# A change to a kernel

A Trainium2 kernel in raw Bass. Each change is traced through the code before it is run; then its result is given, and at the end why.

## The inputs

From the reference program:

~~~python
D_MODEL = 1024
BATCH = 1
SEQ = 512
DEPTH = 2
DEC_BATCH = 8
DEC_SEQ = 8
PAST_LEN = 2048
PAGE_SIZE = 128
N_EVEN = (DEPTH + 1) // 2
N_ODD = DEPTH // 2
ALPHA = (2 * DEPTH) ** 0.25
BETA = (8 * DEPTH) ** -0.25
LN_EPS = 1e-5
RMS_EPS = 1e-6
F32 = jnp.float32
A_WIDTH = D_MODEL // 2
POOL_WINDOWS = (2, 4, 8, 16)
A_GROUPS = len(POOL_WINDOWS)
A_GROUP_DIM = A_WIDTH // A_GROUPS
POOL_BUF = max(POOL_WINDOWS) - 1
B_WIDTH = D_MODEL // 2
B_HEADS = 4
B_HEAD_DIM = B_WIDTH // B_HEADS
CHUNK = 128
EVEN_IN = A_WIDTH + 2 * B_WIDTH
C_WIDTH = D_MODEL // 2
C_HEAD_DIM = 64
C_HEADS = C_WIDTH // C_HEAD_DIM
C_DECAY_LORA = 64
C_ICLR_LORA = 64
C_GATE_LORA = 128
C_COLS = 3 * C_WIDTH + C_DECAY_LORA + C_ICLR_LORA + C_GATE_LORA
RWKV_GN_EPS = 64e-5
D_HEADS = 8
D_NOPE = 64
D_ROPE = 32
D_VDIM = 64
Q_LORA = 256
KV_LORA = 128
D_WIDTH = D_HEADS * D_VDIM
D_COLS = Q_LORA + KV_LORA + D_ROPE
ODD_IN = C_COLS + D_COLS
MLA_SCALE = (D_NOPE + D_ROPE) ** -0.5
ROPE_BASE = 10000.0
~~~

The reference program's inputs, by name, type and shape:

~~~text
x_prompt: float32 [1, 512, 1024]
x_sample: float32 [8, 8, 1024]
state_pool_buf: float32 [1, 8, 15, 512]
state_rwkv: float32 [1, 8, 8, 64, 64]
state_shift: float32 [1, 8, 1, 1792]
cache_ckv: float32 [1, 160, 128, 128]
cache_kpe: float32 [1, 160, 128, 32]
page_table: int32 [8, 16]
ln_g: float32 [2, 2, 1024]
ln_b: float32 [2, 2, 1024]
w_in_even: float32 [1, 1024, 1536]
pool_w: float32 [1, 4, 128, 128]
pool_scale: float32 [1, 512]
sgu_ln_g: float32 [1, 512]
sgu_ln_b: float32 [1, 512]
sgu_w: float32 [1, 4, 128, 128]
sgu_b: float32 [1, 4, 128]
w_out_even: float32 [1, 1024, 1024]
w_in_odd: float32 [1, 1024, 2208]
rwkv_mu: float32 [1, 1792]
rwkv_w0: float32 [1, 512]
rwkv_w2: float32 [1, 64, 512]
rwkv_a0: float32 [1, 512]
rwkv_a2: float32 [1, 64, 512]
rwkv_g2: float32 [1, 128, 512]
rwkv_kk: float32 [1, 512]
rwkv_ka: float32 [1, 512]
rwkv_rk: float32 [1, 512]
rwkv_gn_g: float32 [1, 512]
rwkv_gn_b: float32 [1, 512]
mla_gq: float32 [1, 256]
mla_gkv: float32 [1, 128]
mla_wuq: float32 [1, 256, 768]
mla_wuk: float32 [1, 8, 128, 64]
mla_wuv: float32 [1, 8, 128, 64]
w_out_odd: float32 [1, 1024, 1024]
w_router: float32 [1024, 16]
router_bias: float32 [16]
w_gate: float32 [2, 16, 1024, 256]
w_up: float32 [2, 16, 1024, 256]
w_down: float32 [2, 16, 256, 1024]
~~~

## The kernel

This version passes the check below. Parts that the changes do not touch are left out, as marked.

~~~python
from contextlib import ExitStack
import numpy as np
import concourse.bass as bass
from concourse import mybir
ALU = mybir.AluOpType
ACT = mybir.ActivationFunctionType
AX = mybir.AxisListType
F32 = mybir.dt.float32
P = 128
D_MODEL = 1024
KC = D_MODEL // P
SEQ = 512
DEC_B, DEC_T = 8, 8
NS = DEC_B * DEC_T
T = SEQ + NS
ROWS = [P] * (SEQ // P) + [NS]
NT = len(ROWS)
SPLITS = [(0, SEQ), (SEQ, NS)]
# ... lines 19 to 29 left out
Q_LORA, KV_LORA, D_ROPE, D_NOPE = 256, 128, 32, 64
# ... lines 31 to 34 left out
PAST = 2048
PAGE = 128
NPG = PAST // PAGE
N_EXP, EPG, NG = 16, 4, 4
D_EXP = 256
# ... lines 40 to 42 left out
NBANK = 8
BIG = 1e30
SLOT = 2048
NSLOT = 5
def constant_table():
    cols = {}
    parts = []
    at = 0
    def put(name, a):
        nonlocal at
        full = np.zeros((P, a.shape[1]), np.float32)
        full[:a.shape[0]] = a
        cols[name] = (at, a.shape[1])
        at += a.shape[1]
        parts.append(full)
    i = np.arange(P)[:, None]
    t = np.arange(P)[None, :]
    chunk = i // CH == t // CH
    sub = i // SUB == t // SUB
    put("ident", np.eye(P))
    put("lane", i % D_ROPE * 1.0)
    put("mNd", sub & (i < t))
    put("mNo", chunk & ~sub & (i < t))
    put("mG2", chunk & (i < t))
    put("mG3", -1.0 * (chunk & (i <= t)))
    put("mG4", chunk & (i <= t))
    put("mMd", sub & (i > t))
# ... lines 70 to 75 stand in the diff
    put("sNd", same & (i < t))
    put("sG3", -1.0 * (same & (i <= t)))
    put("sG4", same & (i <= t))
    put("sMd", same & (i > t))
    put("scum", np.concatenate([same & (i <= t), same & (i < t)], 1))
    put("ofbatch", i // DEC_T == np.arange(DEC_B)[None, :])
    q = np.arange(NS)[:, None] % DEC_T
    b, k = np.arange(DEC_B)[None, :, None], np.arange(NS)[None, None, :]
    seen = (k // DEC_T == b) & (k % DEC_T <= q[:, :, None])
    put("negS", np.where(seen, 0.0, -BIG).reshape(NS, -1))
    corr = np.ones((P, HB, 16))
    for g, w in enumerate(WINDOWS):
        corr[:, g] = (w / np.minimum(w, np.arange(16) + 1.0))[None]
    put("corr", corr.reshape(P, -1))
    put("iota", np.tile(np.arange(N_EXP) - float(N_EXP), (P, 1)))
    put("headof", (np.arange(P)[:, None] // HD == np.arange(P)[None, :] // HD) * 1.0)
    pos = np.concatenate([np.arange(SEQ), PAST + np.tile(np.arange(DEC_T), DEC_B)]).astype(np.float32)
    half = D_ROPE // 2
# ... lines 94 to 103 left out
CONST, CCOL = constant_table()
LAYERS = 2
JOBS = {}
N_JOBS = 0
def reserve(name, n=1):
    global N_JOBS
    JOBS[name] = (N_JOBS, n)
    N_JOBS += n
# ... lines 112 to 116 left out
for layer in range(LAYERS):
    L = f"{layer}."
# ... lines 119 to 123 left out
    else:
# ... lines 125 to 143 left out
        for u in range(N_ATT + LAG):
            if u < N_ATT:
                if u % 4 == 0:
                    reserve(f"q{u // 4}", 4)
                reserve(f"S{u}")
            if u >= LAG:
                reserve(f"PT{u - LAG}")
                reserve(f"O{u - LAG}")
                if (u - LAG) % 4 == 3:
                    reserve(f"yd{(u - LAG) // 4}")
        for b in range(DEC_B + 1):
            if b < DEC_B:
                reserve(f"Sb{b}", 5)
            if b > 0:
                reserve(f"PTb{b - 1}", 3)
                reserve(f"Ob{b - 1}")
        reserve("ydS")
# ... lines 161 to 175 stand in the diff
    BLOCKS.append((key, last_job))
for n in range(6):
    block(("ein", n), job("au", 4 * n + 3) if n < 4 else job("v", NT - 1))
for layer in range(LAYERS):
    if layer == 1:
        for n in range(9):
            block(("oin", n), job("c", 4 * n + 3) if n < 7 else job("dtok", NT - 1))
        for n in range(NSLOT):
            block(("scratch", n), job("ydS"))
# ... lines 185 to 192 stand in the diff
def columns(spec):
    at, out = 0, {}
    for name, n in spec:
        out[name] = (at, n)
        at += n
    return out, at
# ... lines 199 to 203 left out
def pack(spec, width, parts):
    out = np.zeros((P, width), np.float32)
    for name, a in parts.items():
        at, n = spec[name]
        out[:a.shape[0], at:at + n] = np.asarray(a).reshape(a.shape[0], n)
    return out
def lay_out(i):
    f = lambda name: np.asarray(i[name])
    rep = lambda a: np.broadcast_to(a.reshape(1, -1), (P, a.size))
    colsof = lambda a: a.reshape(-1, P).T
    def chunks(w):
        return w.reshape(-1, P, w.shape[1]).transpose(1, 0, 2)
    stream = np.zeros((len(LOADED), P, SLOT), np.float32)
    for r, n in enumerate(LOADED):
        kind, *rest = BLOCKS[n][0]
        if kind in ("ein", "oin"):
            w = chunks(f("w_in_even" if kind == "ein" else "w_in_odd")[0][:, 256 * rest[0]:256 * rest[0] + 256])
            stream[r].reshape(P, KC, 256)[:, :, 0:w.shape[2]] = w
# ... lines 222 to 227 stand in the diff
    xp = f("x_prompt")[0]
    x = np.zeros((P, NT, D_MODEL), np.float32)
    x[:, 0:4] = xp.reshape(4, P, D_MODEL).transpose(1, 0, 2)
    x[0:NS, 4] = xs
    xT = np.concatenate([xp, xs]).T.reshape(KC, P, T).transpose(1, 0, 2).reshape(P, -1)
# ... lines 233 to 236 left out
    for b in range(DEC_B):
        q = slice(DEC_T * b, DEC_T * b + DEC_T)
# ... lines 239 to 243 left out
    buf = f("state_pool_buf")[0].reshape(DEC_B, POOL_BUF, HB, P).transpose(3, 2, 0, 1).reshape(P, -1)
# ... lines 245 to 273 left out
def lay_back(o):
# ... lines 275 to 283 left out
    return (prompt(o["x"]), sample(o["x"]), pool_p, pool_s, o["sgu"].reshape(1, DEC_B, DEC_T, 512), st_p, st_s,
            sh[0:1].reshape(1, 1, 1, C_COLS), sh[1:].reshape(1, DEC_B, 1, C_COLS),
            prompt(o["ckv"])[None], sample(o["ckv"])[None], prompt(o["kpe"])[None], sample(o["kpe"])[None])
def program(nc, A, outs, upto=99):
    ctx = ExitStack()
    with ctx:
        def sb(name, cols, rows=P):
            return ctx.enter_context(nc.sbuf_tensor(name, [rows, cols], F32))
        def sem(name):
            return ctx.enter_context(nc.semaphore(name))
        banks = [ctx.enter_context(nc.psum_tensor(f"bank{b}", [P, 512], F32)) for b in range(NBANK)]
        const = sb("const", CONST.shape[1])
        x_t = sb("x", NT * D_MODEL)
        acc_t = sb("acc", NT * D_MODEL)
        xT_t = sb("xT", KC * T)
        cat_t = sb("cat", KC * T)
        ring = sb("ring", NSLOT * SLOT)
# ... lines 301 to 307 stand in the diff
            v = t[:, at:at + n]
            names = "abcd"[:len(shape)]
            if len(shape) > 1:
                v = v.rearrange(f"p ({' '.join(names)}) -> p {' '.join(names)}", **dict(zip(names, shape)))
            return v
        x = view(x_t, 0, NT, D_MODEL)
        acc = view(acc_t, 0, NT, D_MODEL)
        xT = view(xT_t, 0, KC, T)
        cat = view(cat_t, 0, KC, T)
        def c(name, rows=P):
            at, n = CCOL[name]
            return const[0:rows, at:at + n]
        def slot(n, *shape):
            return view(ring, (n % NSLOT) * SLOT, *shape)
        ident = c("ident")
# ... lines 323 to 326 left out
        filled = [sem(f"filled{b}") for b in range(NBANK)]
        emptied = [sem(f"emptied{b}") for b in range(NBANK)]
        slot_loaded = [sem(f"slot_loaded{s}") for s in range(NSLOT)]
# ... lines 330 to 345 left out
        ln_scaled = sem("ln_scaled")
        ln_done = sem("ln_done")
        stored = sem("stored")
        pooled_ready = sem("pooled_ready")
        vn_var = sem("vn_var")
# ... lines 351 to 356 stand in the diff
        kpe_rows = sem("kpe_rows")
        mla_loaded = sem("mla_loaded")
        page_loaded = [sem(f"page_loaded{i}") for i in range(2)]
        kpe_loaded = [sem(f"kpe_loaded{i}") for i in range(2)]
        pc_begun = sem("pc_begun")
# ... lines 362 to 384 left out
        def bank(n, *shape):
            b = banks[n % NBANK]
            if not shape:
                return b[:, :]
            m = int(np.prod(shape))
            names = "abcd"[:len(shape)]
            v = b[:, 0:m]
            if len(shape) > 1:
                v = v.rearrange(f"p ({' '.join(names)}) -> p {' '.join(names)}", **dict(zip(names, shape)))
            return v
        def claim(pe, n):
            if n >= NBANK:
                pe.wait_ge(emptied[n % NBANK], n // NBANK)
        def done(ins, n):
            ins.then_inc(filled[n % NBANK], 1)
        def take(eng, n):
            eng.wait_ge(filled[n % NBANK], n // NBANK + 1)
        def give(ins, n):
            ins.then_inc(emptied[n % NBANK], 1)
        def landed(eng, first, count):
            for n in range(max(first, first + count - NBANK), first + count):
# ... lines 406 to 411 stand in the diff
            pe.wait_ge(slot_loaded[n % NSLOT], 16 * loads)
            return n
        def stepper(eng, s):
            count = [0]
            def step(ins):
                count[0] += 1
                ins.then_inc(s, 1)
                eng.wait_ge(s, count[0])
            return step
        uT = view(work, 0, HB, T)
        aP = view(work, 2304, HB, 16 + SEQ)
        aS = view(work, 2304 + 2112, HB, DEC_B, POOL_BUF + DEC_T)
        o = 2304 + 2112 + 736
        vn = view(work, o, NT, A_W)
        o += NT * A_W
        sumP = view(work, o, 2, 16 + SEQ)
        o += 2 * (16 + SEQ)
        sumS = view(work, o, 2, DEC_B, POOL_BUF + DEC_T)
        o += 2 * DEC_B * (POOL_BUF + DEC_T)
        even = work[:, o:o + EV_W]
        even_at = o
        o += EV_W
        vstat = view(work, o, NT, HB, 6)
        o += NT * HB * 6
        vmv = view(work, o, NT, HB, 2)
        o += NT * HB * 2
        vrstd = view(work, o, NT, HB)
        o += NT * HB
        assert o <= WORK, o
        def ev(name, *shape):
            return view(work, even_at + EV[name][0], *shape)
        poolw, pscale = ev("poolw", HB, P), ev("pscale", HB)
        WT, WTs = ev("sguT", HB, P), ev("sguTs", HB, NS)
        sbias, sbiasS = ev("sbias", HB, P), ev("sbiasS", HB, NS)
# ... lines 446 to 472 stand in the diff
        stateS = view(work, o, 4, DEC_B, HD)
        o += 4 * DEC_B * HD
        stateP = view(work, o, 4, HD)
        o += 4 * HD
        cqT = view(work, o, 2, T)
        o += 2 * T
        ckvT = view(work, o, T)
        o += T
        kpeT = view(work, o, T)
        o += T
        ckv = view(work, o, NT, KV_LORA)
        o += NT * KV_LORA
        xs_at = o
        xs = view(work, o, CT, T)
        o += CT * T
        assert o <= WORK, o
# ... lines 489 to 557 left out
        assert 2 * SW + 2 * (NPG + 1) * NS + 2048 <= NSLOT * SLOT
        table = ctx.enter_context(nc.sbuf_tensor("table", [1, DEC_B * NPG], mybir.dt.int32))
        kpe_row = ctx.enter_context(nc.sbuf_tensor("kpe_row", [P, 4 * DEC_B], mybir.dt.int32))
        def mla(name, *shape):
            return view(work, ml_at + ML[name][0], *shape)
        wuqn, wuqp, wuqs = mla("wuqn", 2, NH, D_NOPE), mla("wuqp", 2, 2, P), mla("wuqs", 2, 2, P)
        wukT, wuv = mla("wukT", NH, KV_LORA), mla("wuv", NH, HD)
        def tok(tile):
            return slice(P * tile, P * tile + ROWS[tile])
        def store(eng, dst, src):
            n_stores[0] += 1
            eng.dma_start(dst, src).then_inc(stored, 16)
        block = ctx.enter_context(nc.Block())
# ... lines 571 to 577 stand in the diff
                    sp.dma_start(x_t[:, :], A["x"]).then_inc(x_loaded, 16)
                if key[0] == "wout" and key[1:] == (1, 0):
                    sp.wait_ge(table_loaded, 32)
                    landed_all(sp, f"yT{NT - 1}")
                    for b in range(DEC_B):
                        ids = [sp.value_load(table[0:1, b * NPG + i:b * NPG + i + 1], min_val=0,
                                             max_val=A["pages"].shape[0] - 1) for i in range(NPG)]
                        if b >= 2:
                            landed(sp, job(f"Ob{b - 2}"), 1)
                        dst = (xT_t if b % 2 == 0 else acc_t)[:, 0:2 * PGW].rearrange("p (w n) -> p w n", w=2)
# ... lines 588 to 603 stand in the diff
            store(pool, outs["pool_p"].rearrange("p (g r) -> p g r", g=HB), aP[:, :, 16 + SEQ - POOL_BUF:])
            pool.wait_ge(buf_in_place, 1)
            store(pool, outs["pool_s"].rearrange("p (g b r) -> p g b r", g=HB, b=DEC_B), aS[:, :, :, DEC_T:])
            pool.wait_ge(vn_ready, NT)
            store(pool, outs["sgu"], vn[0:NS, NT - 1, :])
            landed_all(pool, "0.out")
            pool.dma_start(wr, A["wr"].rearrange("p (c e) -> p c e", c=KC)).then_inc(router_loaded, 16)
# ... lines 611 to 616 stand in the diff
            pool.dma_start(work[:, rw_at:rw_at + RW_W], A["rwkv"]).then_inc(rwkv_loaded, 16)
            pool.dma_start(stateS, A["state"].rearrange("p (j b v) -> p j b v", j=4, b=DEC_B)).then_inc(state_loaded, 16)
            pool.wait_ge(xs_ready, CT)
            store(pool, outs["shift"].rearrange("p (c n) -> p c n", c=CT), shout)
            pool.wait_ge(mla_rows, 1)
            store(pool, outs["ckv"].rearrange("p (n c) -> p n c", n=NT), ckv)
            store(pool, outs["kpe"].rearrange("p (n c) -> p n c", n=NT), kp4[:, :, 0, :])
            landed_all(pool, f"yT{NT - 1}")
            pool.dma_start(work[:, ml_at:ml_at + ML_W], A["mla"]).then_inc(mla_loaded, 16)
# ... lines 626 to 629 left out
            for b in range(DEC_B):
                if b >= 2:
                    landed(pool, job(f"Ob{b - 2}"), 1)
                for i in range(4):
                    pool.indirect_dma_start(
                        out=kr[b % 2][:, P * i:P * i + P], out_offset=None,
                        in_=A["pages_kpe"].rearrange("g r n -> (g r) n"),
# ... lines 637 to 642 stand in the diff
        @block.tensor
        def _(pe):
            def transpose_x(name, norm):
                for tile in range(NT):
                    r = ROWS[tile]
                    if norm:
                        pe.wait_ge(ln_done, NT * (norm - 1) + tile + 1)
                    for g in range(2):
                        n = job(name, 2 * tile + g)
                        claim(pe, n)
                        for k in range(4):
                            i = pe.transpose(bank(n, 4, P)[:, k, 0:r], x[0:r, tile, P * (4 * g + k):P * (4 * g + k + 1)],
                                             ident[0:r, 0:r])
                        done(i, n)
            def out_projection(layer, name):
                for half in range(2):
                    w = [weights(pe, ("wout", layer, 2 * half + q)) for q in range(2)]
                    for tile in range(NT):
                        n = job(name, NT * half + tile)
                        claim(pe, n)
                        for q in range(2):
                            for k in range(KC):
                                i = pe.matmul(bank(n)[0:ROWS[tile], 256 * q:256 * q + 256], cat[:, k, tok(tile)],
                                              slot(w[q], KC, 256)[:, k, :], start=(k == 0), stop=(k == KC - 1))
                        done(i, n)
            def mixture(layer):
                L = f"{layer}."
                transpose_x(L + "mT", 2 * layer + 1)
                landed_all(pe, L + "mT")
                pe.wait_ge(router_loaded, 32)
                n = job(L + "router")
                claim(pe, n)
                for tile in range(NT):
                    for k in range(KC):
# ... lines 677 to 691 stand in the diff
                    landed(pe, job(f"{L}e{e}"), 8)
                    for half in range(2):
                        for tile in range(NT):
                            n = job(f"{L}e{e}", 8 + NT * half + tile)
                            claim(pe, n)
                            for k in range(2):
                                i = pe.matmul(bank(n)[0:ROWS[tile], :], hT[:, e % 2, k, tok(tile)],
                                              slot(w, 2, D_MODEL)[:, k, 512 * half:512 * half + 512],
                                              start=(k == 0), stop=(k == 1))
                            done(i, n)
            pe.wait_ge(xT_loaded, 16)
            for m in range(8):
                w = weights(pe, ("ein", m // 2))
                for s, (a, nn) in enumerate(SPLITS):
                    n = job("au", 2 * m + s)
                    claim(pe, n)
                    for k in range(KC):
# ... lines 709 to 741 left out
            def odd():
# ... lines 743 to 800 left out
                for tile in range(NT):
                    r = ROWS[tile]
                    tri = c("cum") if r == P else c("scum", r)
# ... lines 804 to 935 left out
            def latent_attention():
# ... lines 937 to 1016 left out
                def batch_values(b):
                    pe.wait_ge(snorm_s, b + 1)
                    for g in range(3):
                        n = job(f"PTb{b}", g)
                        claim(pe, n)
                        for k in range(8 if g < 2 else 1):
                            at = P * (8 * g + k)
# ... lines 1024 to 1054 left out
        def _(act):
            step = stepper(act, act_step)
            def copy_xT(name):
                for tile in range(NT):
                    n = job(name, 2 * tile)
                    take(act, n)
                    give(act.copy(xT[:, 0:4, tok(tile)], bank(n, 4, P)[:, :, 0:ROWS[tile]]), n)
            def norm(k):
# ... lines 1063 to 1065 left out
                for tile in range(NT):
                    r = ROWS[tile]
                    act.activation(x[0:r, tile, :], acc[0:r, tile, :], ACT.Identity, bias=nmr[0:r, tile:tile + 1],
                                   scale=rstd[0:r, tile:tile + 1]).then_inc(ln_scaled, 1)
            def mixture(layer):
                L = f"{layer}."
                copy_xT(L + "mT")
                n = job(L + "router")
# ... lines 1074 to 1085 stand in the diff
                    n = job("au", 2 * m + s)
                    take(act, n)
                    give(act.activation(uT[:, m - 4, a:a + nn], bank(n)[:, 0:nn], ACT.Gelu), n)
            for tile in range(NT):
                n = job("v", tile)
                take(act, n)
                give(act.activation(vn[0:ROWS[tile], tile, :], bank(n)[0:ROWS[tile], :], ACT.Gelu), n)
            act.wait_ge(even_loaded, 16)
            for g in range(HB):
                for s, (a, nn) in enumerate(SPLITS):
# ... lines 1096 to 1245 left out
        def _(dve):
# ... lines 1247 to 1252 left out
            def norm(k):
# ... lines 1254 to 1262 left out
                dve.tensor_scalar(rstd, mv[:, :, 1], LN_EPS, None, ALU.add).then_inc(ln_var, 1)
# ... lines 1264 to 1267 left out
                for tile in range(NT):
# ... lines 1269 to 1271 left out
                    dve.tensor_tensor(x[0:r, tile, :], x[0:r, tile, :], lnp[0:r, D_MODEL:], ALU.add).then_inc(ln_done, 1)
            def residual(name):
                for half in range(2):
                    for tile in range(NT):
# ... lines 1276 to 1278 left out
                        cols = slice(512 * half, 512 * half + 512)
# ... lines 1280 to 1289 left out
            def route(layer):
                n = job(f"{layer}.router")
                landed(dve, n, 1)
                dve.wait_ge(router_loaded, 32)
                step(dve.tensor_tensor(biased, score, rbias.unsqueeze(1).broadcast_to([P, NT, N_EXP]), ALU.add))
                b4 = biased.rearrange("p t (g e) -> p t g e", g=NG)
                first = True
                for i in range(EPG):
                    for j in range(i + 1, EPG):
                        step(dve.tensor_tensor(gs if first else gt, b4[:, :, :, i], b4[:, :, :, j], ALU.add))
                        if not first:
                            step(dve.tensor_tensor(gs, gs, gt, ALU.max))
                        first = False
                first_of(gm, gs, NG)
                gmb = gm.unsqueeze(3).broadcast_to([P, NT, NG, EPG])
                v4 = lambda a: a.rearrange("p t (g e) -> p t g e", g=NG)
                step(dve.tensor_scalar(gt, gm, BIG, -BIG, ALU.mult, ALU.add))
                step(dve.tensor_tensor(v4(t0), v4(biased), gmb, ALU.mult))
                step(dve.tensor_tensor(v4(t0), v4(t0), gt.unsqueeze(3).broadcast_to([P, NT, NG, EPG]), ALU.add))
# ... lines 1309 to 1321 stand in the diff
                for tile in range(NT):
                    r = ROWS[tile]
# ... lines 1324 to 1350 stand in the diff
            dve.wait_ge(even_loaded, 16)
            step(dve.tensor_tensor(WT, WT, c("triu").unsqueeze(1).broadcast_to([P, HB, P]), ALU.mult))
            dve.tensor_tensor(WTs[0:NS], WTs[0:NS], c("triu", NS)[:, 0:NS].unsqueeze(1).broadcast_to([NS, HB, NS]),
                              ALU.mult).then_inc(mask_applied, 1)
            dve.wait_ge(buf_loaded, 16)
# ... lines 1356 to 1366 left out
            landed(dve, job("au"), 8)
# ... lines 1368 to 1401 left out
            dve.tensor_scalar(vrstd, vmv[:, :, :, 1], LN_EPS, None, ALU.add).then_inc(vn_var, 1)
            dve.wait_ge(vn_std, 1)
            step(dve.reciprocal(vrstd, vrstd))
            for tile in range(NT):
# ... lines 1406 to 1411 left out
                dve.tensor_tensor(vn[0:r, tile, :], vn[0:r, tile, :], sgb[0:r, :], ALU.add).then_inc(vn_ready, 1)
# ... lines 1413 to 1427 left out
            def odd():
# ... lines 1429 to 1472 left out
                half = D_ROPE // 2
# ... lines 1474 to 1524 left out
                for tile in range(NT):
                    r = ROWS[tile]
                    for q in range(2):
# ... lines 1528 to 1530 left out
                        at = (slice(None), slice(2 * q, 2 * q + 2), tok(tile))
# ... lines 1532 to 1548 left out
            def recurrence(tile):
# ... lines 1550 to 1558 left out
                for step_name in (STEPS if prompt else STEPS_S):
                    for s in range(2):
# ... lines 1561 to 1575 left out
                        elif step_name in ("X1", "X2", "X3", "Z", "TT"):
# ... lines 1577 to 1579 left out
                            else:
                                before = {"X2": "X1", "X3": "X2", "Z": "X3", "TT": "Z"}[step_name]
# ... lines 1582 to 1638 left out
                dve.tensor_scalar(grs[0:r], gmv[0:r, :, 1], GN_EPS, None, ALU.add).then_inc(gn_var, 1)
# ... lines 1640 to 1651 left out
            def latent_attention():
# ... lines 1653 to 1669 left out
                dve.sem_inc(qpe_ready, 1) if False else dve.memset(rinv[:, 0:1], 0.0).then_inc(qpe_ready, 1)
# ... lines 1671 to 1696 left out
                def batch_peak(b):
                    row = sS[0:NS, b % 2, :]
# ... lines 1699 to 1709 left out
                for b in range(DEC_B):
# ... lines 1711 to 1713 left out
                    row = sS[0:NS, b % 2, :]
                    dve.tensor_scalar(row, row, rinv[0:NS, 2:3], None, ALU.mult).then_inc(snorm_s, 1)
# ... lines 1716 to 1737 left out
~~~

## The check

Each version is built for the chip and then run in the instruction-level simulator with its race detector on. The run must end, and the outputs must be finite and agree with the reference within bounds. A version can fail by a data race, a semaphore race, a deadlock, NaN or inf, wrong values, a read of memory that it has not written, or a refusal by the build. The simulator fills memory that was never written with NaN and refuses most reads of bytes that still belong to an earlier tile. The race detector takes semaphore waits and drains, with what follows from them, as order. Queue order serves between TensorE's matmuls and transposes, except in the row-tile case below; on another engine it does not order a compute instruction's write after an earlier compute instruction's read, whatever the distance. It also counts as data races, when nothing orders them, two engines on one PSUM bank and 32-partition quadrant, reads included; two matmuls from different row tiles of one tiling mode into one bank and quadrant; and two Pool instructions in which different Q7 cores both read or both write the same 16 partitions, the cores being counted from each operand's start partition. A wait on an engine's compute instruction covers its earlier compute instructions. Most reads of SBUF or PSUM bytes last written under another tensor's name are refused, padding included.

## Change 1, to the kernel above

~~~diff
--- before.py
+++ after.py
@@ -70,6 +70,9 @@
     put("cum", np.concatenate([chunk & (i <= t), chunk & (i < t)], 1))
     put("triu", i <= t)
     put("negtri", np.where(t <= i, 0.0, -BIG))
+    put("before", i < t)
+    put("ones", np.ones((P, P)))
+    put("rowbase", np.tile(P * np.arange(N_EXP) * 1.0, (P, 1)))
     i = np.arange(NS)[:, None]
     t = np.arange(NS)[None, :]
     same = i // DEC_T == t // DEC_T
@@ -161,15 +164,27 @@
     reserve(L + "out", 2 * NT)
     reserve(L + "mT", 2 * NT)
     reserve(L + "router")
+    reserve(L + "pos")
     for e in range(N_EXP):
         reserve(f"{L}e{e}", 8 + 2 * NT)
 def job(name, i=0):
     first, n = JOBS[name]
     assert 0 <= i < n, (name, i)
     return first + i
+SPARSE = ["T0", "T1", "GU", "HT", "D0", "D1"]
+SPARSE_ORDER = {}
+for kind in ("T0", "T1"):
+    SPARSE_ORDER[0, kind] = len(SPARSE_ORDER)
+for e in range(N_EXP + 1):
+    for at, kind in ((e + 1, "T0"), (e + 1, "T1"), (e - 1, "HT"), (e, "GU"), (e - 1, "D0"), (e - 1, "D1")):
+        if 0 <= at < N_EXP:
+            SPARSE_ORDER[at, kind] = len(SPARSE_ORDER)
+def sparse_job(layer, e, kind):
+    return job(f"{layer}.e0") + SPARSE_ORDER[e, kind]
 def unit_job(tile, step, parity):
     return job(f"unit{tile}", 2 * (STEPS if tile < NT - 1 else STEPS_S).index(step) + parity)
 BLOCKS = []
+FIRST_EXPERT_BLOCK = []
 BLOCK_AT = {}
 def block(key, last_job):
     BLOCK_AT[key] = len(BLOCKS)
@@ -185,8 +200,10 @@
     for n in range(4):
         block(("wout", layer, n), job(f"{layer}.out", NT * (n // 2) + NT - 1))
     for e in range(N_EXP):
-        block(("w_gate", layer, e), job(f"{layer}.e{e}", 6))
-        block(("w_up", layer, e), job(f"{layer}.e{e}", 7))
+        if e == 0:
+            FIRST_EXPERT_BLOCK.append(len(BLOCKS))
+        for q in range(2):
+            block(("w_gu", layer, e, q), job(f"{layer}.e{e}", 7))
         block(("w_down", layer, e), job(f"{layer}.e{e}", 7 + 2 * NT))
 LOADED = [n for n, (key, _) in enumerate(BLOCKS) if key[0] != "scratch"]
 ROW_AT = {n: i for i, n in enumerate(LOADED)}
@@ -222,6 +239,9 @@
         elif kind == "wout":
             w = f("w_out_even" if rest[0] == 0 else "w_out_odd")[0]
             stream[r] = chunks(w[:, 256 * rest[1]:256 * rest[1] + 256]).reshape(P, SLOT)
+        elif kind == "w_gu":
+            both = [chunks(f(k)[rest[0], rest[1]])[:, 4 * rest[2]:4 * rest[2] + 4] for k in ("w_gate", "w_up")]
+            stream[r] = np.concatenate(both, 2).reshape(P, SLOT)
         else:
             stream[r] = chunks(f(kind)[rest[0], rest[1]]).reshape(P, SLOT)
     xs = f("x_sample").reshape(NS, D_MODEL)
@@ -301,7 +321,7 @@
         lnp = sb("lnp", 2 * D_MODEL)
         stat = sb("stat", 512)
         router = sb("router", (KC + 1) * N_EXP)
-        WORK = 16740
+        WORK = 16450
         work = sb("work", WORK)
         def view(t, at, *shape):
             n = int(np.prod(shape))
@@ -351,6 +371,15 @@
         vn_std = sem("vn_std")
         vn_ready = sem("vn_ready")
         gates_ready = sem("gates_ready")
+        sel_ready = sem("sel_ready")
+        rows_ready = sem("rows_ready")
+        rows_cleared = sem("rows_cleared")
+        scattered = [sem(f"scattered{k}") for k in range(LAYERS)]
+        xg_loaded = [[sem(f"xg_loaded{k}{i}") for i in range(2)] for k in range(LAYERS)]
+        silu_done = [sem(f"silu_done{k}") for k in range(LAYERS)]
+        y_stored = [[sem(f"y_stored{k}{i}") for i in range(2)] for k in range(LAYERS)]
+        combined = [sem(f"combined{k}") for k in range(LAYERS)]
+        gathered = [[sem(f"gathered{k}{i}") for i in range(NT)] for k in range(LAYERS)]
         rwkv_loaded = sem("rwkv_loaded")
         state_loaded = sem("state_loaded")
         table_loaded = sem("table_loaded")
@@ -406,6 +435,11 @@
                 eng.wait_ge(emptied[n % NBANK], n // NBANK + 1)
         def landed_all(eng, name):
             landed(eng, *JOBS[name])
+        def ejob(layer, e, kind):
+            return sparse_job(layer, e, kind)
+        def is_crowded(eng, layer):
+            eng.wait_ge(rows_ready, layer + 1)
+            return eng.value_load(crowded[0:1, 0:1], min_val=0, max_val=1)
         def weights(pe, key):
             n = BLOCK_AT[key]
             loads = sum(1 for m in LOADED if m <= n and m % NSLOT == n % NSLOT)
@@ -446,27 +480,38 @@
         sgg, sgb = ev("sgg", A_W), ev("sgb", A_W)
         bufT = view(acc_t, 0, HB, DEC_B, POOL_BUF)
         pooled = view(acc_t, 512, HB, T)
+        wr = view(router, 0, KC, N_EXP)
+        rbias = view(router, KC * N_EXP, N_EXP)
         hT = view(work, 0, 2, 2, T)
         hg = view(work, 2304, 2, 2, T)
         o = 4608
-        wr = view(router, 0, KC, N_EXP)
-        rbias = view(router, KC * N_EXP, N_EXP)
         g_ = []
-        for _ in range(6):
+        for _ in range(7):
             g_.append(view(work, o, NT, N_EXP))
             o += NT * N_EXP
-        score, biased, t0, t1, sel, gates = g_
-        gs = view(work, o, NT, NG)
-        o += NT * NG
-        gt = view(work, o, NT, NG)
-        o += NT * NG
-        gm = view(work, o, NT, NG)
-        o += NT * NG
+        score, biased, t0, t1, sel, both, gates = g_
+        gs, gt, gm = (view(work, o + NT * NG * i, NT, NG) for i in range(3))
+        o += 3 * NT * NG
         s1 = view(work, o, NT)
-        o += NT
-        s2 = view(work, o, NT)
-        o += NT
-        assert o <= WORK
+        s2 = view(work, o + NT, NT)
+        row = view(work, o + 2 * NT, NT, 2)
+        gate2 = view(work, o + 4 * NT, NT, 2)
+        total = view(work, o + 6 * NT, N_EXP)
+        o += 6 * NT + N_EXP
+        assert o <= 5600, o
+        o = 5600
+        xg = view(work, o, 2, D_MODEL)
+        xgT = view(work, o + 2048, 2, KC, P)
+        hgS = view(work, o + 4096, D_EXP)
+        hS = view(work, o + 4352, 2, D_EXP)
+        hTS = view(work, o + 4864, 2, 2, P)
+        yS = view(work, o + 5376, 2, D_MODEL)
+        yg = view(work, o, NT, 2, D_MODEL)
+        zero = work[:, WORK - D_MODEL - 16:WORK - 16]
+        rowi = ctx.enter_context(nc.sbuf_tensor("rowi", [P, NT * 2], mybir.dt.int32))
+        crowded = ctx.enter_context(nc.sbuf_tensor("crowded", [1, 1], mybir.dt.int32))
+        xrows = nc.dram_tensor("xrows", [N_EXP * P, D_MODEL], F32).ap()
+        yrows = nc.dram_tensor("yrows", [N_EXP * P, D_MODEL], F32).ap()
         o = 0
         rw_at = o
         o += RW_W
@@ -571,7 +616,14 @@
         @block.sync
         def _(sp):
             sp.dma_start(xT_t[:, :], A["xT"]).then_inc(xT_loaded, 16)
-            for n, (key, _) in enumerate(BLOCKS):
+            def load(n, last_job):
+                if last_job is not None:
+                    take(sp, last_job)
+                if BLOCKS[n][0][0] != "scratch":
+                    sp.dma_start(slot(n, SLOT), A["stream"][ROW_AT[n]]).then_inc(slot_loaded[n % NSLOT], 16)
+            n = 0
+            while n < len(BLOCKS):
+                key = BLOCKS[n][0]
                 if n == 2:
                     sp.dma_start(const[:, :], A["const"]).then_inc(const_loaded, 16)
                 if n == 5:
@@ -588,16 +640,61 @@
                         for i, page in enumerate(ids):
                             src = A["pages"][bass.ds(page, 1), :, :].rearrange("o p n -> p (o n)")
                             sp.dma_start(dst[:, :, P * i:P * i + P], src.rearrange("p (w n) -> p w n", w=2)).then_inc(page_loaded[b % 2], 16)
-                if n >= NSLOT:
-                    take(sp, BLOCKS[n - NSLOT][1])
-                if key[0] != "scratch":
-                    sp.dma_start(slot(n, SLOT), A["stream"][ROW_AT[n]]).then_inc(slot_loaded[n % NSLOT], 16)
+                if key[0] in ("w_gu", "w_down") and n - NSLOT >= FIRST_EXPERT_BLOCK[key[1]]:
+                    layer = key[1]
+                    rest = range(n, FIRST_EXPERT_BLOCK[layer] + 3 * N_EXP)
+                    flag = is_crowded(sp, layer)
+                    with sp.If(flag > 0):
+                        for m in rest:
+                            load(m, BLOCKS[m - NSLOT][1])
+                    with sp.Else():
+                        for m in rest:
+                            _, _, e, *q = BLOCKS[m - NSLOT][0]
+                            load(m, ejob(layer, e, "GU" if q else "D1"))
+                    n = rest.stop
+                    continue
+                load(n, BLOCKS[n - NSLOT][1] if n >= NSLOT else None)
+                n += 1
         @block.gpsimd
         def _(pool):
             def ln_params(k):
                 pool.dma_start(lnp[:, :], A["ln"][k].partition_broadcast(P)).then_inc(ln_loaded, 16)
+            def pool_mixture(layer):
+                flag = is_crowded(pool, layer)
+                with pool.If(flag > 0):
+                    pool.nop()
+                with pool.Else():
+                    pool.wait_ge(rows_cleared, 16)
+                    for tile in range(NT):
+                        r = ROWS[tile]
+                        for k in range(2):
+                            pool.indirect_dma_start(
+                                out=xrows, out_offset=bass.IndirectOffsetOnAxis(ap=rowi[0:r, 2 * tile + k:2 * tile + k + 1], axis=0),
+                                in_=x[0:r, tile, :], in_offset=None).then_inc(scattered[layer], 16)
+                    pool.wait_ge(scattered[layer], 32 * NT)
+                    def load_rows(e):
+                        pool.dma_start(xg[:, e % 2, :], xrows[P * e:P * e + P, :]).then_inc(xg_loaded[layer][e % 2], 16)
+                    load_rows(0)
+                    load_rows(1)
+                    for e in range(N_EXP):
+                        if e + 2 < N_EXP:
+                            take(pool, ejob(layer, e, "T1"))
+                            load_rows(e + 2)
+                        landed(pool, ejob(layer, e, "D0"), 2)
+                        pool.dma_start(yrows[P * e:P * e + P, :], yS[:, e % 2, :]).then_inc(y_stored[layer][e % 2], 16)
+                    for i in range(2):
+                        pool.wait_ge(y_stored[layer][i], 8 * N_EXP)
+                    for tile in range(NT):
+                        r = ROWS[tile]
+                        for k in range(2):
+                            pool.indirect_dma_start(
+                                out=yg[0:r, tile, k, :], out_offset=None, in_=yrows,
+                                in_offset=bass.IndirectOffsetOnAxis(ap=rowi[0:r, 2 * tile + k:2 * tile + k + 1], axis=0))\
+                                .then_inc(gathered[layer][tile], 16)
             pool.dma_start(even, A["even"]).then_inc(even_loaded, 16)
             pool.wait_ge(cleared, 1)
+            pool.dma_start(xrows.rearrange("(e p) d -> p e d", p=P), zero.unsqueeze(1).broadcast_to([P, N_EXP, D_MODEL]))\
+                .then_inc(rows_cleared, 16)
             pool.dma_start(bufT, A["buf"].rearrange("p (g b r) -> p g b r", g=HB, b=DEC_B)).then_inc(buf_loaded, 16)
             ln_params(0)
             landed_all(pool, "au")
@@ -611,6 +708,7 @@
             pool.dma_start(rbias, A["rbias"]).then_inc(router_loaded, 16)
             pool.wait_ge(ln_done, NT)
             ln_params(1)
+            pool_mixture(0)
             pool.dma_start(table[:, :], A["table"]).then_inc(table_loaded, 16)
             pool.dma_start(kpe_row[:, :], A["table_kpe"]).then_inc(table_loaded, 16)
             pool.wait_ge(ln_scaled, 2 * NT)
@@ -637,6 +735,7 @@
                         in_offset=bass.IndirectOffsetOnAxis(ap=kpe_row[:, 4 * b + i:4 * b + i + 1], axis=0))                        .then_inc(kpe_loaded[b % 2], 16)
             pool.wait_ge(ln_done, 3 * NT)
             ln_params(3)
+            pool_mixture(1)
             pool.wait_ge(ln_done, 2 * LAYERS * NT)
             store(pool, outs["x"], x_t[:, :])
             pool.wait_ge(stored, 16 * n_stores[0])
@@ -677,15 +776,82 @@
                         i = pe.matmul(bank(n, NT, N_EXP)[0:ROWS[tile], tile, :], xT[:, k, tok(tile)], wr[:, k, :],
                                       start=(k == 0), stop=(k == KC - 1))
                 done(i, n)
+                n = job(L + "pos")
+                pe.wait_ge(sel_ready, layer + 1)
+                claim(pe, n)
+                pos = bank(n, NT + 1, N_EXP)
+                for tile in range(NT + 1):
+                    m = P if tile == NT else ROWS[tile]
+                    for q in range(min(tile, NT - 1) + 1):
+                        r = ROWS[q]
+                        tri = c("before", r)[:, 0:m] if q == tile else c("ones", r)[:, 0:m]
+                        i = pe.matmul(pos[0:m, tile, :], tri, both[0:r, q, :], start=(q == 0),
+                                      stop=(q == min(tile, NT - 1)))
+                done(i, n)
+                flag = is_crowded(pe, layer)
+                with pe.If(flag > 0):
+                    every_expert(layer)
+                with pe.Else():
+                    own_tokens(layer)
+            def own_tokens(layer):
+                def turn_rows(e):
+                    pe.wait_ge(xg_loaded[layer][e % 2], 16 * (e // 2 + 1))
+                    for g in range(2):
+                        n = ejob(layer, e, f"T{g}")
+                        claim(pe, n)
+                        for k in range(4):
+                            i = pe.transpose(bank(n, 4, P)[:, k, :], xg[:, e % 2, P * (4 * g + k):P * (4 * g + k + 1)], ident)
+                        done(i, n)
+                def hidden(e):
+                    w = [weights(pe, ("w_gu", layer, e, q)) for q in range(2)]
+                    landed(pe, ejob(layer, e, "T0"), 2)
+                    n = ejob(layer, e, "GU")
+                    claim(pe, n)
+                    for k in range(KC):
+                        i = pe.matmul(bank(n), xgT[:, e % 2, k, :], slot(w[k // 4], 4, 512)[:, k % 4, :],
+                                      start=(k == 0), stop=(k == KC - 1))
+                    done(i, n)
+                def turn_hidden(e):
+                    landed(pe, ejob(layer, e, "GU"), 1)
+                    n = ejob(layer, e, "HT")
+                    claim(pe, n)
+                    for k in range(2):
+                        i = pe.transpose(bank(n, 4, P)[:, k, :], hS[:, e % 2, P * k:P * k + P], ident)
+                    done(i, n)
+                def output(e):
+                    w = weights(pe, ("w_down", layer, e))
+                    landed(pe, ejob(layer, e, "HT"), 1)
+                    for half in range(2):
+                        n = ejob(layer, e, f"D{half}")
+                        if half == 0 and e >= 2:
+                            pe.wait_ge(y_stored[layer][e % 2], 16 * (e // 2))
+                        claim(pe, n)
+                        for k in range(2):
+                            i = pe.matmul(bank(n), hTS[:, e % 2, k, :], slot(w, 2, D_MODEL)[:, k, 512 * half:512 * half + 512],
+                                          start=(k == 0), stop=(k == 1))
+                        done(i, n)
+                turn_rows(0)
+                for e in range(N_EXP + 1):
+                    if e + 1 < N_EXP:
+                        turn_rows(e + 1)
+                    if e > 0:
+                        turn_hidden(e - 1)
+                    if e < N_EXP:
+                        hidden(e)
+                    if e > 0:
+                        output(e - 1)
+            def every_expert(layer):
+                L = f"{layer}."
                 for e in range(N_EXP):
-                    w = [weights(pe, (kind, layer, e)) for kind in ("w_gate", "w_up")]
+                    w = [weights(pe, ("w_gu", layer, e, q)) for q in range(2)]
                     for m in range(2):
                         for s, (a, nn) in enumerate(SPLITS):
                             for u in range(2):
                                 n = job(f"{L}e{e}", 4 * m + 2 * s + u)
                                 claim(pe, n)
                                 for k in range(KC):
-                                    i = pe.matmul(bank(n)[:, 0:nn], slot(w[u], KC, 256)[:, k, P * m:P * m + P],
+                                    at = D_EXP * u + P * m
+                                    i = pe.matmul(bank(n)[:, 0:nn], slot(w[k // 4], 4, 512)[:, k % 4, at:at + P],
                                                   xT[:, k, a:a + nn], start=(k == 0), stop=(k == KC - 1))
                                 done(i, n)
                     w = weights(pe, ("w_down", layer, e))
@@ -1074,12 +1240,34 @@
                 take(act, n)
                 act.activation(score[:, 0:4, :], bank(n, NT, N_EXP)[:, 0:4, :], ACT.Sigmoid).then_inc(act_step, 1)
                 give(act.activation(score[0:NS, 4, :], bank(n, NT, N_EXP)[0:NS, 4, :], ACT.Sigmoid), n)
-                for e in range(N_EXP):
-                    for m in range(2):
-                        for s, (a, nn) in enumerate(SPLITS):
-                            n = job(f"{L}e{e}", 4 * m + 2 * s)
+                flag = is_crowded(act, layer)
+                with act.If(flag > 0):
+                    for e in range(N_EXP):
+                        for m in range(2):
+                            for s, (a, nn) in enumerate(SPLITS):
+                                n = job(f"{L}e{e}", 4 * m + 2 * s)
+                                take(act, n)
+                                give(act.activation(hg[:, e % 2, m, a:a + nn], bank(n)[:, 0:nn], ACT.Silu), n)
+                with act.Else():
+                    for e in range(-1, N_EXP + 1):
+                        if e + 1 < N_EXP:
+                            n = ejob(layer, e + 1, "T0")
                             take(act, n)
-                            give(act.activation(hg[:, e % 2, m, a:a + nn], bank(n)[:, 0:nn], ACT.Silu), n)
+                            give(act.copy(xgT[:, (e + 1) % 2, 0:4, :], bank(n, 4, P)), n)
+                        if e > 0:
+                            n = ejob(layer, e - 1, "HT")
+                            take(act, n)
+                            give(act.copy(hTS[:, (e - 1) % 2, :, :], bank(n, 2, P)), n)
+                        if 0 <= e < N_EXP:
+                            n = ejob(layer, e, "GU")
+                            take(act, n)
+                            if e > 0:
+                                landed(act, ejob(layer, e - 1, "GU"), 1)
+                            act.activation(hgS, bank(n)[:, 0:D_EXP], ACT.Silu).then_inc(silu_done[layer], 1)
+                        if e > 0:
+                            n = ejob(layer, e - 1, "D0")
+                            take(act, n)
+                            give(act.copy(yS[:, (e - 1) % 2, 0:512], bank(n)), n)
                 norm(2 * layer + 1)
             for m in range(4, 8):
                 for s, (a, nn) in enumerate(SPLITS):
@@ -1309,13 +1497,31 @@
                 first_of(sel, t0, N_EXP)
                 step(dve.scalar_tensor_tensor(t0, sel, -2 * BIG, t0, ALU.mult, ALU.add))
                 first_of(t1, t0, N_EXP)
-                step(dve.tensor_tensor(sel, sel, t1, ALU.add))
-                step(dve.tensor_tensor(gates, sel, score, ALU.mult))
+                dve.tensor_tensor(both, sel, t1, ALU.add).then_inc(sel_ready, 1)
+                dve.wait_ge(sel_ready, layer + 1)
+                step(dve.tensor_tensor(gates, both, score, ALU.mult))
                 step(dve.tensor_reduce(s2, gates, AX.X, ALU.add))
                 step(dve.reciprocal(s2, s2))
                 dve.tensor_tensor(gates, gates, s2.unsqueeze(2).broadcast_to([P, NT, N_EXP]), ALU.mult)\
                     .then_inc(gates_ready, 1)
                 dve.wait_ge(gates_ready, layer + 1)
+                n = job(f"{layer}.pos")
+                take(dve, n)
+                pos = bank(n, NT + 1, N_EXP)
+                base = c("rowbase")
+                dve.tensor_tensor(t0[:, 0:4], pos[:, 0:4], base.unsqueeze(1).broadcast_to([P, 4, N_EXP]), ALU.add)
+                dve.tensor_tensor(t0[0:NS, 4], pos[0:NS, 4], base[0:NS], ALU.add)
+                give(dve.tensor_copy(total, pos[:, NT]), n)
+                landed(dve, n, 1)
+                for k, one in enumerate((sel, t1)):
+                    step(dve.tensor_tensor(biased, one, t0, ALU.mult))
+                    step(dve.tensor_reduce(row[:, :, k], biased, AX.X, ALU.add))
+                    step(dve.tensor_tensor(biased, one, gates, ALU.mult))
+                    step(dve.tensor_reduce(gate2[:, :, k], biased, AX.X, ALU.add))
+                step(dve.tensor_copy(rowi[:, :], row.rearrange("p t k -> p (t k)")))
+                step(dve.tensor_reduce(s1[:, 0:1], total, AX.X, ALU.max))
+                step(dve.tensor_scalar(s1[:, 0:1], s1[:, 0:1], float(P), None, ALU.is_gt))
+                dve.tensor_copy(crowded[0:1, 0:1], s1[0:1, 0:1]).then_inc(rows_ready, 1)
             def mixture(layer):
                 L = f"{layer}."
                 copy_xT(L + "mT")
@@ -1324,27 +1530,60 @@
                     i = dve.tensor_scalar(acc[0:r, tile, :], x[0:r, tile, :], ALPHA, None, ALU.mult)
                 step(i)
                 route(layer)
-                for e in range(N_EXP):
-                    for m in range(2):
-                        for s, (a, nn) in enumerate(SPLITS):
-                            n = job(f"{L}e{e}", 4 * m + 2 * s)
-                            landed(dve, n, 1)
-                            take(dve, n + 1)
-                            give(dve.tensor_tensor(hT[:, e % 2, m, a:a + nn], hg[:, e % 2, m, a:a + nn],
-                                                   bank(n + 1)[:, 0:nn], ALU.mult), n + 1)
-                    for half in range(2):
+                flag = is_crowded(dve, layer)
+                with dve.If(flag > 0):
+                    for e in range(N_EXP):
+                        for m in range(2):
+                            for s, (a, nn) in enumerate(SPLITS):
+                                n = job(f"{L}e{e}", 4 * m + 2 * s)
+                                landed(dve, n, 1)
+                                take(dve, n + 1)
+                                give(dve.tensor_tensor(hT[:, e % 2, m, a:a + nn], hg[:, e % 2, m, a:a + nn],
+                                                       bank(n + 1)[:, 0:nn], ALU.mult), n + 1)
+                        for half in range(2):
+                            for tile in range(NT):
+                                r = ROWS[tile]
+                                n = job(f"{L}e{e}", 8 + NT * half + tile)
+                                take(dve, n)
+                                cols = slice(512 * half, 512 * half + 512)
+                                give(dve.scalar_tensor_tensor(acc[0:r, tile, cols], bank(n)[0:r, :], gates[0:r, tile, e:e + 1],
+                                                              acc[0:r, tile, cols], ALU.mult, ALU.add), n)
+                    landed_all(dve, f"{L}e{N_EXP - 1}")
+                with dve.Else():
+                    for e in range(-1, N_EXP + 1):
+                        if e + 1 < N_EXP:
+                            n = ejob(layer, e + 1, "T1")
+                            take(dve, n)
+                            give(dve.tensor_copy(xgT[:, (e + 1) % 2, 4:8, :], bank(n, 4, P)), n)
+                        if 0 <= e < N_EXP:
+                            n = ejob(layer, e, "GU")
+                            dve.wait_ge(silu_done[layer], e + 1)
+                            give(dve.tensor_tensor(hS[:, e % 2, :], hgS, bank(n)[:, D_EXP:], ALU.mult), n)
+                        if e > 0:
+                            n = ejob(layer, e - 1, "D1")
+                            take(dve, n)
+                            give(dve.tensor_copy(yS[:, (e - 1) % 2, 512:], bank(n)), n)
+                    for k in range(2):
                         for tile in range(NT):
                             r = ROWS[tile]
-                            n = job(f"{L}e{e}", 8 + NT * half + tile)
-                            take(dve, n)
-                            cols = slice(512 * half, 512 * half + 512)
-                            give(dve.scalar_tensor_tensor(acc[0:r, tile, cols], bank(n)[0:r, :], gates[0:r, tile, e:e + 1],
-                                                          acc[0:r, tile, cols], ALU.mult, ALU.add), n)
-                landed_all(dve, f"{L}e{N_EXP - 1}")
+                            if k == 0:
+                                dve.wait_ge(gathered[layer][tile], 32)
+                            else:
+                                dve.wait_ge(combined[layer], tile + 1)
+                            i = dve.scalar_tensor_tensor(acc[0:r, tile, :], yg[0:r, tile, k, :], gate2[0:r, tile, k:k + 1],
+                                                         acc[0:r, tile, :], ALU.mult, ALU.add)
+                            i.then_inc(combined[layer], 1)
+                    dve.wait_ge(combined[layer], 2 * NT)
+                    landed(dve, ejob(layer, N_EXP - 1, "D1") - NBANK + 1, NBANK)
+                    skipped = (N_EXP * (8 + 2 * NT) - N_EXP * len(SPARSE)) // NBANK
+                    for b in range(NBANK):
+                        dve.sem_inc(filled[b], skipped)
+                        dve.sem_inc(emptied[b], skipped)
                 norm(2 * layer + 1)
             dve.memset(aP[:, :, 0:16], 0.0)
             dve.memset(stat[:, :], 0.0)
             dve.memset(vmv, 0.0)
+            dve.memset(zero, 0.0)
             step(dve.memset(acc_t[:, :], 0.0))
             dve.memset(aS[:, :, :, 0:1], 0.0).then_inc(cleared, 1)
             dve.wait_ge(const_loaded, 16)
~~~

### Trace

**Step 1, hunks in order.**
- Constants: `before`, `ones`, `rowbase`, 272 new columns.
- Jobs: `pos` reserved after `router`. `SPARSE_ORDER` numbers six jobs per expert from `e0` on.
- Blocks: `w_gate`/`w_up` become `w_gu` halves. `lay_out` packs them.
- `WORK` 16740 to 16450. 27 semaphores. Helpers `ejob`, `is_crowded`.
- Views: `both`, `row`, `gate2`, `total`, `xg`…`yS`, `yg`, `zero`; tensors `rowi`, `crowded`; DRAM `xrows`, `yrows`.
- SP: expert loads branch on the flag. Pool: clear, scatter, load, store, gather.
- PE: `pos` matmuls, `own_tokens`, `every_expert` on the new weight layout. ACT and DVE: both branches; DVE adds `skipped` to `filled` and `emptied`.

**Step 2, constants and weights.** `before` is put while `i`, `t` still have P values, so lhsT[k, m] = (k < m), a count of earlier rows. `both` in `lay_out` has shape [P, 4, 512], gate in 0:256 and up in 256:512. PE uses `slot(w[k // 4], 4, 512)[:, k % 4, at:at + P]` with `at = D_EXP * u + P * m`. The halves agree. `w_down` keeps its form.

**Step 3, space.** Columns: -290 + 272 + 10 + 1 = -7, that is -28 bytes per partition. If each tensor rounds up to 32 bytes, `work` gives back 1152, `const` takes 1088, `rowi` 64 and `crowded` 32: +32. The whole total needs left-out lines (rope columns), so it cannot be formed. The odd layout must meet `assert o <= WORK`; without RW_W it takes 2048 + 256 + 1152 + 576 + 576 + 640 + 8064 = 13312, if HD is 64 and CT is 14. RW_W is left out. Both points stay as a small build risk.

**Step 4, work layout.** The g_ buffers end at 4608 + 560 + 60 + 46 = 5274, below 5600. `xg` to `yS` span 5600..13024; `yg` spans 5600..15840; `zero` is 15410..16434. The even views end near 12392 with the EV names that are printed, so `zero` is free in that phase. DVE memsets it ahead of the `cleared` increment, and Pool waits for `cleared` before copying it out. `yg` overwrites its head only after `pool.wait_ge(rows_cleared, 16)`.

**Step 5, do old stores still read these bytes?** The sgu store reads `vn` tile 4 at 7200..7712, and `load_rows` writes `xg` up to 7648. No wait on `stored` is printed in between. However, Pool reaches that load only past `rows_ready`, from a DVE that waited on `router_loaded` 32, an increment of Pool DMAs issued after the store. The Trainium skill's DMA page says that within one queue of one SDMA engine a later descriptor's completion guarantees earlier ones have finished reading. Each engine's share is covered by the +1 of that engine, and 16 per DMA is awaited. In layer 1 the `ckv` store precedes the `mla` load in the same way. State stores sit in left-out lines.

**Step 6, routing.** `both` is written with `sel_ready`; PE waits for layer + 1. For tile 0, one matmul with `before`. For tile 2: `ones` for q = 0, 1, `before` for q = 2. For tile 4: M = 64, q = 0..3 `ones`, q = 4 with K = 64. For tile NT: five `ones` matmuls giving totals on 128 rows. Groups are sequential in one bank, so each `start` clears bits of finished groups only. DVE reads `pos[0:NS, 4]` alone for the short tile. One input is PSUM, one SBUF: legal. `landed(dve, n, 1)` orders t0 and total before their use.

**Step 7, rows 64..127 of tile 4.** Here t0 keeps stale values, about -2e30 at a chosen entry, and the cast to int32 saturates or wraps. Scatter and gather use `rowi[0:r]`, the combine uses `gate2[0:r]`, and totals use `both[0:r]`. The garbage is finite in t0 as far as the previous chain was, and never reaches an output.

**Step 8, bank jobs.** PE order is T0(0), T1(0), T0(1), T1(1), GU(0), then T0(2), T1(2), HT(0), GU(1), D0(0), D1(0). `SPARSE_ORDER` builds the same list, ending in D1(15) at 95. ACT takes T0, HT, GU, D0 and DVE T1, GU, D1 in the same order. A claim eight back always falls in an earlier iteration, already consumable. No cycle there.

**Step 9, double buffers.** `hgS` is rewritten after `landed(act, GU(e - 1))`. DVE reads the GU bank only after `silu_done`, so one engine is on that bank. xgT(e + 1) follows T0/T1(e + 1), issued after GU(e - 1) that read it. hS(e) follows GU(e), behind HT(e - 2). yS(e) is protected by `y_stored` 16 * (e // 2) before D0: e = 2 needs 16, e = 15 needs 112. The final wait is 128 per parity, eight stores of 16.

**Step 10, Pool loop against PE.** PE at iteration e needs xg(e + 1). Pool issues it at its iteration e - 1, after T1(e - 1) and after D0/D1(e - 2), which PE issued one iteration before. It advances. Scatter count: ten DMAs of 16 = 160 = 32 * NT. Rows written by different scatters are unique, since positions are unique per expert. `yg` overwrites `xg`..`yS` after all stores, which follow every reader.

**Step 11, SP.** First branch trip is m = F + 5 on GU(0); F + 6 also GU(0); F + 7 on D1(0). The last, F + 47, waits GU(14). w_gu(2) needs D1(0), which PE issues at iteration 1, ahead of GU(2) at iteration 2. Blocks F to F + 4 wait on non-expert jobs. No cycle.

**Step 12, catch-up.** 288 - 96 = 192 jobs, 24 per bank. Could a wait be met by the wrong increment? `landed` on the last eight jobs covers every bank, so all sparse increments precede. SP's waits on sparse jobs are forced earlier because PE needed w_down(15); Pool's precede `gathered`. `filled[b]` is raised before `emptied[b]`, so PE's next increment follows. Later SP waits, such as e14 + 7, exceed the 96 sparse jobs and are met only by the skip.

**Step 13, flag and steppers.** `crowded` is written with `rows_ready`; all five engines wait before `value_load`. Its layer 1 rewrite follows layer 0 reads: SP through slot loads, Pool through `gathered`, PE and ACT through jobs. No `step` call stands inside a branch, so counts agree either way. The branch with 128 or fewer rows bounds positions below 128; `is_gt` on P matches.

**Step 14, combine.** k = 0 waits `gathered` 32 for both gathers; k = 1 tile 4 waits `combined` 5, then 10 at the end. acc is ordered.

**Step 15, forecast.** No printed line gives a fault. Remaining doubts are the byte total, left-out state stores, the detector's view of the unwaited scatters into `xrows`, and `sem_inc`, which no executed passing line exercised. The riskiest new access is the gather into `yg` over live buffers; the `y_stored` wait of `8 * N_EXP` closes it. A pass is the likelier result.

Verdict before the run: it passes the check (chance of passing: 71 in 100).

### Result

The version passed the check.

## Why change 1 passed

A near version failed with a semaphore race:

~~~text
SemaphoreRace: Pool (I-2445) increments semaphore 156:y_stored0 from 224 to 240 and is not ordered after PE (I-5765)'s wait for it >= 224, which can be met by Pool (I-2442) (incremented it to 224) and also by this update: on hardware the wait may pass after either.
~~~

From that version to this one:

~~~diff
--- before.py
+++ after.py
@@ -378,5 +378,5 @@
         xg_loaded = [[sem(f"xg_loaded{k}{i}") for i in range(2)] for k in range(LAYERS)]
         silu_done = [sem(f"silu_done{k}") for k in range(LAYERS)]
-        y_stored = [sem(f"y_stored{k}") for k in range(LAYERS)]
+        y_stored = [[sem(f"y_stored{k}{i}") for i in range(2)] for k in range(LAYERS)]
         combined = [sem(f"combined{k}") for k in range(LAYERS)]
         gathered = [[sem(f"gathered{k}{i}") for i in range(NT)] for k in range(LAYERS)]
@@ -682,6 +682,7 @@
                             load_rows(e + 2)
                         landed(pool, ejob(layer, e, "D0"), 2)
-                        pool.dma_start(yrows[P * e:P * e + P, :], yS[:, e % 2, :]).then_inc(y_stored[layer], 16)
-                    pool.wait_ge(y_stored[layer], 16 * N_EXP)
+                        pool.dma_start(yrows[P * e:P * e + P, :], yS[:, e % 2, :]).then_inc(y_stored[layer][e % 2], 16)
+                    for i in range(2):
+                        pool.wait_ge(y_stored[layer][i], 8 * N_EXP)
                     for tile in range(NT):
                         r = ROWS[tile]
@@ -824,5 +825,5 @@
                         n = ejob(layer, e, f"D{half}")
                         if half == 0 and e >= 2:
-                            pe.wait_ge(y_stored[layer], 16 * (e - 1))
+                            pe.wait_ge(y_stored[layer][e % 2], 16 * (e // 2))
                         claim(pe, n)
                         for k in range(2):
~~~

The likeliest break is reuse of the two `yS` halves. D0(e) must wait until the store of expert e - 2 has left its half, while the store of e - 1 may be in flight.

In the near version both halves counted on one `y_stored`, and PE waited for `16 * (e - 1)`. The message's 224 is e = 15: the store of expert 13 brings 14 × 16 = 224, that of expert 14 brings 240. Expert 14's store needs only D0(14) and D1(14), which PE issued before this wait, so nothing holds its increments back. The message states the rule: the wait can be met by either update. The DMA page gives the chip's reason: increments come from engines that finish independently, so two DMAs in flight on one semaphore can fill the count before the earlier has landed.

Here each half has its own semaphore. For e = 15 the odd one needs `16 * (e // 2)` = 112, exactly the seven stores of experts 1 to 13. Its next increment is expert 15's store, behind `landed(pool, ejob(layer, e, "D0"), 2)`, hence behind D0(15), which follows the wait on PE. At the end 8 stores per half give 128 = `8 * N_EXP`.

The trace in hindsight. Step 9 decided it: it recounted 16, 112 and 128 on `y_stored` per parity, and these are right. It treated them as counts only. It did not ask whether another store in flight could meet the wait; step 12 put that question to `filled` and `emptied` alone. So the reason for the split semaphore was used without being named. Steps 3 and 5 rested partly on left-out lines (the space total, `RW_W`, the state stores), and the cast behaviour in step 7 was a guess. The pass settles, for the check, the byte total, the scatters into `xrows` and the `sem_inc` catch-up; it settles nothing about the chip.

To carry over. When DMA stores from a double buffer signal a consumer that waits for an older store while a newer one may be in flight, check that each increment the wait does not count is ordered after the wait or after the increments it counts; a semaphore for each buffer half, as here, is one way to get this.
